# A change to a kernel

A Trainium2 kernel in Tile. Each change is traced through the code before it is run; then its result is given, and at the end why.

## The inputs

From the reference program:

~~~python
D_MODEL = 1024
BATCH = 1
SEQ = 1024
DEPTH = 1
MEM_TOKENS = 256
S5_WIDTH = D_MODEL // 4
S5_GROUP_CH = 16
S5_GROUPS = S5_WIDTH // S5_GROUP_CH
S5_STATE = 64
S5_MAX_RE = -1e-4
S5_DT_MIN = 1e-3
S5_DT_MAX = 1e-1
MLA_HEADS = 8
MLA_NOPE_DIM = 64
MLA_ROPE_DIM = 32
MLA_QK_DIM = MLA_NOPE_DIM + MLA_ROPE_DIM
MLA_V_DIM = 64
MLA_Q_RANK = D_MODEL // 4
MLA_KV_RANK = D_MODEL // 4
ROPE_THETA = 10000.0
Q_BLOCK = 128
XATTN_HEADS = 4
XATTN_HEAD_DIM = D_MODEL // XATTN_HEADS
MLP_HIDDEN = 4 * D_MODEL
LN_EPS = 1e-5
RMS_EPS = 1e-6
NEG_INF = -1e30
POS_OFFSET_MAX = 4096
DN_ALPHA = (2.0 * DEPTH) ** 0.25
DN_BETA = (8.0 * DEPTH) ** -0.25
IN_S5 = S5_WIDTH
IN_Q = MLA_Q_RANK
IN_KV = MLA_KV_RANK
IN_KR = MLA_ROPE_DIM
IN_GATE = 2 * D_MODEL
IN_WIDTH = IN_S5 + IN_Q + IN_KV + IN_KR + IN_GATE
kernel_name = "hybrid_s5_mla_gated_deepnorm_layer"
_first_inputs = setup_inputs
_narrow_inputs = setup_inputs
~~~

The reference program's inputs, by name, type and shape:

~~~text
x: float32 [1, 1024, 1024]
mem: float32 [1, 256, 1024]
positions: int32 [1, 1024]
ln_in_g: float32 [1024]
ln_in_b: float32 [1024]
w_in: float32 [1, 1024, 2848]
s5_lam_re: float32 [1, 16, 64]
s5_lam_im: float32 [1, 16, 64]
s5_log_dt: float32 [1, 16]
s5_b_re: float32 [1, 16, 64, 16]
s5_b_im: float32 [1, 16, 64, 16]
s5_c_re: float32 [1, 16, 16, 64]
s5_c_im: float32 [1, 16, 16, 64]
s5_d: float32 [1, 256]
w_glu: float32 [1, 256, 2048]
q_norm_g: float32 [1, 256]
w_uq: float32 [1, 256, 768]
kv_norm_g: float32 [1, 256]
w_ukv: float32 [1, 256, 1024]
w_oa: float32 [1, 512, 1024]
w_o: float32 [1, 1024, 1024]
ln1_g: float32 [1, 1024]
ln1_b: float32 [1, 1024]
w_xq: float32 [1, 1024, 1024]
w_xk: float32 [1, 1024, 1024]
w_xv: float32 [1, 1024, 1024]
w_xo: float32 [1, 1024, 1024]
ln2_g: float32 [1, 1024]
ln2_b: float32 [1, 1024]
w_up: float32 [1, 1024, 4096]
w_down: float32 [1, 4096, 1024]
ln3_g: float32 [1, 1024]
ln3_b: float32 [1, 1024]
~~~

## The kernel

This version passes the check below. Parts that the changes do not touch are left out, as marked.

~~~python
import math
from contextlib import ExitStack
import numpy as np
import concourse.bass as bass
import concourse.tile as tile
from concourse import mybir
F32 = mybir.dt.float32
FR = mybir.dt.float32r
BF = mybir.dt.bfloat16
I32 = mybir.dt.int32
AF = mybir.ActivationFunctionType
ALU = mybir.AluOpType
AX = mybir.AxisListType
T = 1024
D = 1024
NT = 8
G, PST, H = 16, 64, 16
ALPHA = 2.0 ** 0.25
LN_EPS = 1e-5
RMS_EPS = 1e-6
C_ID, C_DELTA, C_INV = 0, 128, 144
C_W = 160
S_LR, S_LI, S_DT, S_D, S_BR, S_BI, S_CR, S_CI = 0, 8, 16, 24, 40, 168, 296, 424
S_W = 552
V_LNIN, V_LN1, V_LN2, V_QG, V_KG = 0, 16, 32, 48, 50
V_W = 52
INV = (1.0, 0.5623413324356079, 0.3162277638912201, 0.17782793939113617, 0.10000000149011612, 0.05623413249850273,
# ... lines 28 to 31 left out
class ByK:
    def __init__(self, slots):
        self.s = slots
    def get(self, k, t0, n):
        return self.s[k][0][:, t0:t0 + n], self.s[k][1][:, t0:t0 + n]
class ByHalf:
    def __init__(self, halves):
        self.s = halves
    def get(self, k, t0, n):
        h, l = self.s[t0 // 512][k // 2]
        o = (k % 2) * 512 + t0 % 512
        return h[:, o:o + n], l[:, o:o + n]
class K:
    def __init__(self, tc, ctx, a):
        self.tc, self.nc, self.a = tc, tc.nc, a
        self.pool = ctx.enter_context(tc.tile_pool(name="sb", bufs=1))
        self.ps = ctx.enter_context(tc.tile_pool(name="ps", bufs=1, space=bass.MemoryType.PSUM))
        self.dr = ctx.enter_context(tc.tile_pool(name="dr", bufs=1, space=bass.MemoryType.DRAM))
        self.n = 0
    NB = {"a": 31, "w": 8, "raw": 2, "x": 8, "t": 4, "ps1": 4, "ps2": 2}
    def nm(self, s):
        self.n += 1
        return f"{s}{self.n}"
    def slot(self, tag="a"):
        return self.pool.tile([128, 1024], F32, tag=tag, bufs=self.NB[tag], name=self.nm("s" + tag))
    def half(self):
        return self.pool.tile([128, 512], F32, tag="t", bufs=self.NB["t"], name=self.nm("t"))
    def small(self, shape, dt=F32, tag=None, bufs=1):
        n = self.nm("c")
        return self.pool.tile(shape, dt, tag=tag or n, bufs=bufs, name=n)
    def bank(self):
        return self.ps.tile([128, 512], F32, tag="ps1", bufs=self.NB["ps1"], name=self.nm("b"))
    def bank2(self):
        return self.ps.tile([128, 1024], F32, tag="ps2", bufs=self.NB["ps2"], name=self.nm("bb"))
    def split_w(self, src, cols=1024, tag="w"):
        nc = self.nc
        if cols <= 512:
            z = self.slot(tag)
            hi, lo = z[:, 0:512], z[:, 512:1024]
        else:
            hi, lo = self.slot(tag), self.slot(tag)
        raw = self.slot("raw")
        nc.sync.dma_start(raw[:, :cols], src)
        nc.scalar.copy(hi[:, :cols].bitcast(FR), raw[:, :cols])
        nc.gpsimd.tensor_sub(lo[:, :cols].bitcast(FR), raw[:, :cols], hi[:, :cols])
        return hi, lo
    def mm3(self, out, A, B, start, stop):
        mm = self.nc.tensor.matmul
        mm(out, A[0].bitcast(FR), B[0].bitcast(FR), start=start, stop=False)
        mm(out, A[0].bitcast(FR), B[1].bitcast(FR), start=False, stop=False)
        mm(out, A[1].bitcast(FR), B[0].bitcast(FR), start=False, stop=stop)
    def rsqrt(self, v, n):
        nc = self.nc
        y = self.small([128, 8], tag="nwy", bufs=2)[:, :n]
        t = self.small([128, 8], tag="nwt", bufs=2)[:, :n]
        yi, vi = y.bitcast(I32), v.bitcast(I32)
        nc.vector.tensor_scalar(yi, vi, 1, None, op0=ALU.logical_shift_right)
        nc.vector.tensor_scalar(yi, yi, -1, 0x5F3759DF, op0=ALU.mult, op1=ALU.add)
        for _ in range(3):
            nc.vector.tensor_mul(t, y, y)
            nc.vector.scalar_tensor_tensor(t, t, -0.5, v, op0=ALU.mult, op1=ALU.mult)
            nc.vector.scalar_tensor_tensor(y, t, 1.5, y, op0=ALU.add, op1=ALU.mult)
        return y
    def ln_stats(self, tiles):
        nc = self.nc
        n = len(tiles)
        mv = self.small([128, 8, 2], tag="mv", bufs=2)
        for i, x in enumerate(tiles):
            st = self.small([128, 2, 6], tag="bst", bufs=4)
            nc.vector.bn_stats(st[:, 0, :], x[:, 0:512])
            nc.vector.bn_stats(st[:, 1, :], x[:, 512:1024])
            nc.vector.bn_aggr(mv[:, i, :], st)
        v = self.small([128, 8], tag="lnv", bufs=2)[:, :n]
        nc.vector.tensor_scalar(v, mv[:, :n, 1], LN_EPS, None, op0=ALU.add)
        y = self.rsqrt(v, n)
        for i, x in enumerate(tiles):
            nc.vector.tensor_scalar(x, x, mv[:, i, 0:1], y[:, i:i + 1], op0=ALU.subtract, op1=ALU.mult)
        return mv, y
    def to_feature(self, tiles, nk, scale, bias, dst):
        nc = self.nc
        for k in range(nk):
            b = self.bank()
            for j, x in enumerate(tiles):
                nc.tensor.transpose(b[:, j * 128:(j + 1) * 128], x[:, k * 128:(k + 1) * 128], self.ident)
            hi, lo = dst(k)
            t = self.half()
            for z in (hi.bitcast(FR), t):
                if bias is None:
                    nc.scalar.activation(z, b, AF.Copy, scale=scale[:, k:k + 1])
                else:
                    nc.scalar.activation(z, b, AF.Identity, scale=scale[:, k:k + 1], bias=bias[:, k:k + 1])
            (nc.gpsimd if k % 3 == 2 else nc.vector).tensor_sub(lo.bitcast(FR), t, hi)
    def ln_T(self, tiles, voff, dst):
        self.to_feature(tiles, 8, self.vec[:, voff:voff + 8], self.vec[:, voff + 8:voff + 16], dst)
    def ln_half(self, tiles, voff):
        sl = [(self.slot(), self.slot()) for _ in range(4)]
        def dst(k):
            o = (k % 2) * 512
            return sl[k // 2][0][:, o:o + 512], sl[k // 2][1][:, o:o + 512]
        self.ln_T(tiles, voff, dst)
        return sl
    def residual(self, tiles, i):
        nc = self.nc
        gb = []
        for j in range(2):
            t = self.slot("w")
            nc.sync.dma_start(t, self.a["lnrow"][2 * i + j:2 * i + j + 1, :].broadcast_to([128, 1024]))
            nc.scalar.mul(t, t, ALPHA)
            gb.append(t)
        for x in tiles:
            nc.vector.tensor_mul(x, x, gb[0])
            nc.gpsimd.tensor_add(x, x, gb[1])
    def ws_gemm(self, src, KT, rhs, halves, epi, W=None):
        hi, lo = W or self.split_w(src, KT * 128)
        for hf in halves:
            b = self.bank()
            for k in range(KT):
                w = (hi[:, k * 128:(k + 1) * 128], lo[:, k * 128:(k + 1) * 128])
                self.mm3(b, w, rhs(k, hf), k == 0, k == KT - 1)
            epi(hf, b)
    def accumulate(self, acc, lhs, wsrc, kps, whole=False):
        nc = self.nc
        def load(nh):
            return [self.split_w(wsrc[kp, nh].rearrange("p k n -> p (k n)")) for kp in kps]
        def one(t, nh, W):
            b = self.bank()
            for i, kp in enumerate(kps):
                for j in range(2):
                    w = (W[i][0][:, j * 512:(j + 1) * 512], W[i][1][:, j * 512:(j + 1) * 512])
                    self.mm3(b, lhs(2 * kp + j, t), w, i == 0 and j == 0, i == len(kps) - 1 and j == 1)
            v = acc[t][:, nh * 512:(nh + 1) * 512]
            nc.vector.tensor_add(v, b, v)
        if whole:
            W = [load(0), load(1)]
# ... lines 166 to 168 left out
        else:
            for nh in range(2):
                W = load(nh)
                for t in range(NT):
                    one(t, nh, W)
    def exp_small(self, x, n, tmp):
        nc = self.nc
        V = nc.vector
        k, r, p, e = tmp
        V.tensor_scalar(x, x, -175.0, 100.0, op0=ALU.max, op1=ALU.min)
        V.tensor_scalar(k, x, 1.4426950408889634, 12582912.0, op0=ALU.mult, op1=ALU.add)
        V.tensor_scalar(k, k, 12582912.0, None, op0=ALU.subtract)
# ... lines 181 to 187 left out
        V.tensor_scalar(p, p, 1.0, None, op0=ALU.add)
        V.tensor_scalar(e, k, 0.5, 12582912.0, op0=ALU.mult, op1=ALU.add)
        V.tensor_scalar(e, e, 12582912.0, None, op0=ALU.subtract)
# ... lines 191 to 197 left out
    def sincos(self, s, c, x, tmp):
        V = self.nc.vector
        q, p, m = tmp
        V.tensor_scalar(q, x, INV2PI, 12582912.0, op0=ALU.mult, op1=ALU.add)
        V.tensor_scalar(q, q, 12582912.0, None, op0=ALU.subtract)
        for c0 in PIO2:
            V.scalar_tensor_tensor(x, q, -c0, x, op0=ALU.mult, op1=ALU.add)
        V.tensor_scalar(m, q, 0.25, 12582912.0, op0=ALU.mult, op1=ALU.add)
        V.tensor_scalar(m, m, 12582912.0, None, op0=ALU.subtract)
# ... lines 207 to 213 left out
        V.scalar_tensor_tensor(s, p, 1.0, x, op0=ALU.add, op1=ALU.mult)
# ... lines 215 to 219 left out
        V.tensor_scalar(c, p, 1.0, None, op0=ALU.add)
        V.tensor_scalar(p, q, -1.0, None, op0=ALU.mult)
        V.tensor_tensor(p, p, q, op=ALU.max)
        V.tensor_scalar(m, p, -1.0, 2.0, op0=ALU.mult, op1=ALU.add)
        V.tensor_mul(q, q, m)
        V.tensor_scalar(m, m, 1.0, None, op0=ALU.subtract)
# ... lines 226 to 231 left out
    def cmul(self, E, or_, oi, ar, ai, br, bi, t):
        E.tensor_mul(or_, ar, br)
        E.tensor_mul(t, ai, bi)
        E.tensor_sub(or_, or_, t)
        E.tensor_mul(oi, ar, bi)
        E.tensor_mul(t, ai, br)
        E.tensor_add(oi, oi, t)
def body(tc, ctx, a, dbg=None):
    k_ = K(tc, ctx, a)
    nc = tc.nc
    V, A, PE, GP = nc.vector, nc.scalar, nc.tensor, nc.gpsimd
    cst = k_.small([128, C_W])
    nc.sync.dma_start(cst, a["cst"])
    X = []
    for t in range(4):
        x = k_.slot("x")
        nc.sync.dma_start(x, a["x"][t * 128:(t + 1) * 128, :])
        X.append(x)
    vec = k_.small([128, V_W])
    nc.sync.dma_start(vec, a["vec"])
    k_.vec = vec
    ident = cst[:, C_ID:C_ID + 128]
    k_.ident = ident
    cb = k_.small([128, 256], BF)
    nc.sync.dma_start(cb, a["cstb"])
    idb, maskb = cb[:, 0:128], cb[:, 128:256]
    h0 = ByK([(k_.slot(), k_.slot()) for _ in range(8)])
    mv0 = k_.small([128, 8])
    rs0 = k_.small([128, 8])
    Wc = []
    for hf in range(2):
        if hf == 1:
            X = []
            for t in range(4, 8):
                x = k_.slot("x")
                nc.sync.dma_start(x, a["x"][t * 128:(t + 1) * 128, :])
                X.append(x)
        mv, y = k_.ln_stats(X)
        V.tensor_copy(mv0[:, hf * 4:hf * 4 + 4], mv[:, 0:4, 0])
        V.tensor_copy(rs0[:, hf * 4:hf * 4 + 4], y)
        if hf == 0:
            for kp in range(4):
                Wc.append(k_.split_w(a["w_c"][kp].rearrange("p k n -> p (k n)")))
        k_.ln_T(X, V_LNIN, lambda k: h0.get(k, hf * 512, 512))
    Wu = []
    for i in range(3):
        n = 3 if i < 2 else 2
        Wu.append(k_.split_w(a["w_u"][:, 3 * i:3 * i + n, :].rearrange("p k n -> p (k n)"), n * 288))
    cT = ByK([(k_.slot(), k_.slot()) for _ in range(4)])
    def c_gemm(hf):
        ts_ = range(4)
        b2 = [k_.bank2(), k_.bank2()]
        bs = [b2[t // 2][:, (t % 2) * 512:(t % 2 + 1) * 512] for t in ts_]
        for k in range(8):
# ... lines 286 to 290 left out
        tl = [xs[t // 2][:, (t % 2) * 512:(t % 2 + 1) * 512] for t in ts_]
        sq = k_.small([128, 8], tag="rmss", bufs=2)
        for t in ts_:
            (V.tensor_copy if t % 2 else A.copy)(tl[t], bs[t])
        for t in ts_:
            junk = k_.half()
            for i in range(2):
                A.activation(junk[:, i * 256:(i + 1) * 256], tl[t][:, i * 256:(i + 1) * 256], AF.Square,
                             accum_out=sq[:, 2 * t + i:2 * t + i + 1])
        V.tensor_scalar(sq, sq, 1.0 / 256, RMS_EPS, op0=ALU.mult, op1=ALU.add)
        y = k_.rsqrt(sq, 8)
        for t in ts_:
            for i in range(2):
                z = tl[t][:, i * 256:(i + 1) * 256]
                V.tensor_scalar(z, z, y[:, 2 * t + i:2 * t + i + 1], None, op0=ALU.mult)
        return tl
    def c_T(hf, tl):
        k_.to_feature(tl, 4, vec[:, V_QG:V_QG + 4], None, lambda k: cT.get(k, hf * 512, 512))
# ... lines 309 to 316 left out
    for s in range(8):
# ... lines 318 to 320 left out
        for k in range(8):
            w = Wu[k // 3]
            c = (k % 3) * 288
            wv = (w[0][:, c:c + 288], w[1][:, c:c + 288])
            st = tuple(z.rearrange("p (c s) -> p s c", s=8)[:, s, :] for z in h0.get(k, 0, 1024))
            k_.mm3(b[:, 0:288], st, wv, k == 0, k == 7)
        for q in range(2):
            A.copy(Uc[q].rearrange("p (g s h) -> p g s h", s=8, h=16)[:, :, 7 - s, :],
# ... lines 329 to 333 left out
    def s5t(n):
        o = off[0]
        off[0] += 8 * n
        return s5[:, o:o + 8 * n].rearrange("p (a b) -> p a b", b=8)
    posi = k_.small([128, 16], I32)
    nc.sync.dma_start(posi, a["pos"])
    posf = k_.small([128, 16])
    V.tensor_copy(posf, posi)
    sc = k_.slot()
# ... lines 343 to 350 left out
    k_.exp_small(dt, 8, e4)
    V.tensor_scalar(lr, lr, -1e-4, None, op0=ALU.min)
    V.tensor_mul(ang[:, 256:264], li, dt)
    mag = sm[:, 4, :]
# ... lines 355 to 367 left out
    V.tensor_add(den, den, t8)
    V.reciprocal(den, den)
    V.tensor_scalar(nr, apr[:, 1, :], 1.0, None, op0=ALU.subtract)
    V.tensor_mul(fr, nr, lr)
# ... lines 372 to 382 left out
    def v3(off):
        return s5[:, off:off + 128].rearrange("p (g h) -> p g h", h=16)
    br, bi, cr, ci = v3(S_BR), v3(S_BI), v3(S_CR), v3(S_CI)
    bbt = tmp
# ... lines 387 to 392 left out
    def pw(z, lo):
        return z[:, lo:lo + 8, :].rearrange("p w g -> p g w").unsqueeze(3).broadcast_to([128, 8, 8, 16])
    def bh(z):
        return z.unsqueeze(2).broadcast_to([128, 8, 8, 16])
    g4r, g4i, o4r, o4i = w4(Gr), w4(Gi), w4(Or), w4(Oi)
    GP.tensor_mul(g4r, pw(apr, 0), bh(bbr))
    V.tensor_mul(t4, pw(api, 0), bh(bbi))
    V.tensor_sub(g4r, g4r, t4)
    GP.tensor_mul(g4i, pw(apr, 0), bh(bbi))
    V.tensor_mul(t4, pw(api, 0), bh(bbr))
    V.tensor_add(g4i, g4i, t4)
    GP.tensor_mul(o4r, pw(apr, 1), bh(cr))
    V.tensor_mul(t4, pw(api, 1), bh(ci))
    V.tensor_sub(o4r, o4r, t4)
    GP.tensor_mul(o4i, pw(apr, 1), bh(ci))
    V.tensor_mul(t4, pw(api, 1), bh(cr))
    V.scalar_tensor_tensor(o4i, o4i, -1.0, t4, op0=ALU.mult, op1=ALU.subtract)
    nci = bt_
    V.tensor_scalar(nci, ci, -1.0, None, op0=ALU.mult)
    d_ga = k_.dr.tile([8, 128, 1024], F32, name="d_ga")
    d_ms = k_.dr.tile([8, 128, 1024], F32, name="d_ms")
    r0_ = lambda k, hf: h0.get(k, hf * 512, 512)
    def ga_gemm(m):
        def epi(hf, b):
            t = k_.half()
            A.activation(t, b, AF.Sigmoid)
            nc.sync.dma_start(d_ga[m, :, hf * 512:(hf + 1) * 512], t)
        k_.ws_gemm(a["w_ga"][m].rearrange("p k n -> p (k n)"), 8, r0_, (0, 1), epi)
# ... lines 421 to 423 left out
    for (src_, dst_) in ((Gr, Gmr), (Gi, Gmi)):
        for q in range(2):
            b = k_.bank()
            for j in range(4):
                gp = 4 * q + j
                PE.transpose(b[:, j * 128:(j + 1) * 128], src_[:, gp * 128:(gp + 1) * 128], ident)
            A.copy(dst_[:, q * 512:(q + 1) * 512], b)
    kb = [k_.bank(), k_.bank()]
    for g in range(G):
        two, gp = g % 2, g // 2
        r0 = two * 64
        o = kb[two][:, gp * 16:(gp + 1) * 16]
        PE.matmul(o, Gr[r0:r0 + 64, gp * 128:(gp + 1) * 128], cr[r0:r0 + 64, gp, :], start=True, stop=False)
        PE.matmul(o, Gi[r0:r0 + 64, gp * 128:(gp + 1) * 128], nci[r0:r0 + 64, gp, :], start=False, stop=True)
    Ko = k_.half()
    dd = k_.half()
# ... lines 440 to 445 left out
    for z in Tt:
        GP.memset(z, 0.0)
    for t in range(8):
        n = 16 * (t + 1)
# ... lines 450 to 457 left out
    V.tensor_tensor(kta, kx, cs, op=ALU.mult)
    V.tensor_tensor(ktb, kx, sn, op=ALU.mult)
# ... lines 460 to 462 left out
    for q in range(2):
        b = k_.bank()
        for j in range(4):
            PE.transpose(b[0:96, j * 128:(j + 1) * 128], krs[:, 4 * q + j, :], ident)
        bv = b[64:96].rearrange("p (s c) -> p s c", s=4)
        hv, lv = (z.rearrange("p (c s) -> p s c", s=8)[64:96, 4 * q:4 * q + 4, :] for z in krT)
# ... lines 469 to 471 left out
    for q in range(4):
        b = k_.bank()
        for j in range(4):
            g = 4 * q + j
            PE.transpose(b[:, j * 128:(j + 1) * 128], Uc[g // 8][:, (g % 8) * 128:(g % 8 + 1) * 128], ident)
        A.copy(Ug[q // 2][:, (q % 2) * 512:(q % 2 + 1) * 512], b)
    ug = lambda g: Ug[g // 8][:, (g % 8) * 128:(g % 8 + 1) * 128]
    Xr, Xi = k_.slot("x"), k_.slot("x")
    for (Xs, Gm) in ((Xr, Gmr), (Xi, Gmi)):
        x3 = Xs.rearrange("p (g c) -> p g c", c=128)
        V.memset(x3[:, :, 0:1], 0.0)
        for q in range(2):
            b = k_.bank()
            for j in range(4):
                gp = 4 * q + j
                for two in range(2):
                    PE.matmul(b[two * 64:two * 64 + 64, j * 128:(j + 1) * 128],
                              Gm[:, gp * 128 + two * 64:gp * 128 + two * 64 + 64], ug(2 * gp + two), start=True, stop=True)
            A.copy(x3[:, 4 * q:4 * q + 4, 1:128], b.rearrange("p (g c) -> p g c", c=128)[:, :, 0:127])
    sct = [k_.slot("x"), k_.slot("x")]
    v4 = lambda z: z.rearrange("p (g b j) -> p g b j", b=16, j=8)
    xr4, xi4 = v4(Xr), v4(Xi)
    def cmac(dr, di, ar, ai, br_, bi_, ts, shape):
        V.tensor_tensor(ts[0], ar, br_, op=ALU.mult)
        V.tensor_tensor(ts[1], ai, bi_, op=ALU.mult)
        V.tensor_tensor(ts[2], ar, bi_, op=ALU.mult)
        V.tensor_tensor(ts[3], ai, br_, op=ALU.mult)
        V.tensor_sub(ts[0], ts[0], ts[1])
        V.tensor_add(ts[2], ts[2], ts[3])
        V.tensor_add(dr, dr, ts[0])
        V.tensor_add(di, di, ts[2])
    a8r, a8i = apr[:, 8, :], api[:, 8, :]
    ts = [sct[0][:, i * 128:(i + 1) * 128].rearrange("p (g b) -> p g b", b=16) for i in range(4)]
    e16 = lambda z: z.unsqueeze(2).broadcast_to([128, 8, 16])
    for j in range(1, 8):
        cmac(xr4[:, :, :, j], xi4[:, :, :, j], e16(a8r), e16(a8i), xr4[:, :, :, j - 1], xi4[:, :, :, j - 1], ts, None)
    pr = s5t(8)
    pi = s5t(8)
    V.tensor_copy(pr[:, 0, :], a8r)
    V.tensor_copy(pi[:, 0, :], a8i)
    tq = sct[0][:, 512:544].rearrange("p (a b) -> p a b", b=8)
    for n in (1, 2, 4):
        k_.cmul(V, pr[:, n:2 * n, :], pi[:, n:2 * n, :], pr[:, 0:n, :], pi[:, 0:n, :],
                pr[:, n - 1:n, :].broadcast_to([128, n, 8]), pi[:, n - 1:n, :].broadcast_to([128, n, 8]), tq[:, 0:n, :])
    sqr = s5t(4)
    sqi = s5t(4)
    V.tensor_copy(sqr[:, 0, :], pr[:, 7, :])
    V.tensor_copy(sqi[:, 0, :], pi[:, 7, :])
    for n in range(1, 4):
        k_.cmul(V, sqr[:, n, :], sqi[:, n, :], sqr[:, n - 1, :], sqi[:, n - 1, :], sqr[:, n - 1, :], sqi[:, n - 1, :], tq[:, 0, :])
    for n in range(4):
        d = 1 << n
        w = 16 - d
        ew = lambda z: z[:, n, :].unsqueeze(2).broadcast_to([128, 8, w])
        cmac(xr4[:, :, d:, 7], xi4[:, :, d:, 7], ew(sqr), ew(sqi), xr4[:, :, :w, 7], xi4[:, :, :w, 7],
             [z[:, :, 0:w] for z in ts], None)
    sh = [128, 8, 15, 7]
    eb = lambda z: z[:, :, 0:15, 7].unsqueeze(3).broadcast_to(sh)
    pb = lambda z: z[:, 0:7, :].rearrange("p w g -> p g w").unsqueeze(2).broadcast_to(sh)
    s4 = [v4(z)[:, :, 0:15, 0:7] for z in sct]
    for (X_, y1, y2, op) in ((xr4, xr4, xi4, ALU.subtract), (xi4, xi4, xr4, ALU.add)):
        V.tensor_tensor(s4[0], pb(pr), eb(y1), op=ALU.mult)
        GP.tensor_tensor(s4[1], pb(pi), eb(y2), op=ALU.mult)
        V.tensor_tensor(s4[0], s4[0], s4[1], op=op)
        V.tensor_add(X_[:, :, 1:, 0:7], X_[:, :, 1:, 0:7], s4[0])
    for m in range(3, 7):
        ga_gemm(m)
    Yt = [k_.slot("x"), k_.slot("x")]
    for q in range(2):
        for two in range(2):
            b = k_.bank()
            r0 = two * 64
            for j in range(4):
                gp = 4 * q + j
                g = 2 * gp + two
                o = b[:, j * 128:(j + 1) * 128]
                PE.matmul(o, ug(g), Tt[q].rearrange("p (t g h) -> p g t h", t=8, h=16)[:, g % 8], start=True, stop=False)
                PE.matmul(o, Xr[r0:r0 + 64, gp * 128:(gp + 1) * 128], Or[r0:r0 + 64, gp * 128:(gp + 1) * 128], start=False, stop=False)
                PE.matmul(o, Xi[r0:r0 + 64, gp * 128:(gp + 1) * 128], Oi[r0:r0 + 64, gp * 128:(gp + 1) * 128], start=False, stop=True)
            A.activation(Yt[q].rearrange("p (t j two h) -> p two j t h", t=8, two=2, h=16)[:, two],
                         b.rearrange("p (g t h) -> p g t h", t=8, h=16), AF.Gelu)
    ga_gemm(7)
    yT = ByK([(k_.slot(), k_.slot()) for _ in range(2)])
    for q in range(2):
        y4 = Yt[q].rearrange("p (t n) -> p t n", t=8)
        for z in range(2):
            b = k_.bank()
            for j in range(4):
                PE.transpose(b[:, j * 128:(j + 1) * 128], y4[:, 4 * z + j], ident)
            bv = b.rearrange("p (t c) -> p t c", t=4)
            hv, lv = (w.rearrange("p (c t) -> p t c", t=8)[:, 4 * z:4 * z + 4, :] for w in yT.s[q])
            A.copy(hv.bitcast(FR), bv)
            V.tensor_sub(lv.bitcast(FR), bv, hv)
    for m in range(8):
        Wg = k_.split_w(a["w_gs"][m].rearrange("p k n -> p (k n)"))
        Wl = k_.split_w(a["w_glu"][m], 512)
        for hf in range(2):
            st = {}
            k_.ws_gemm(None, 8, r0_, (hf,), lambda _, b: st.__setitem__("g", b), W=Wg)
            tg, tb = k_.half(), k_.half()
            A.activation(tg, st["g"], AF.Sigmoid)
            ry = lambda k, h_: yT.get(k, h_ * 512, 512)
            k_.ws_gemm(None, 2, ry, (hf,), lambda _, b: st.__setitem__("b", b), W=(Wl[0][:, 256:512], Wl[1][:, 256:512]))
            A.activation(tb, st["b"], AF.Sigmoid)
            k_.ws_gemm(None, 2, ry, (hf,), lambda _, b: st.__setitem__("a", b), W=(Wl[0][:, 0:256], Wl[1][:, 0:256]))
            V.tensor_mul(tb, st["a"], tb)
            GP.tensor_mul(tb, tb, tg)
            nc.sync.dma_start(d_ms[m, :, hf * 512:(hf + 1) * 512], tb)
    SC = 96 ** -0.5
    VV = [k_.slot() for _ in range(4)]
    Q = [[k_.slot() for _ in range(4)] for _ in range(2)]
    for z in (cos_t, sin_t):
        V.tensor_scalar(z[:, 0:128], z[:, 0:128], SC, None, op0=ALU.mult)
    def v_gemm(h4):
        Wv = k_.split_w(a["w_v"][h4], 512)
        for t in range(8):
            b = k_.bank()
            for k in range(2):
                k_.mm3(b[:, 0:256], cT.get(2 + k, t * 128, 128),
                       (Wv[0][:, k * 256:(k + 1) * 256], Wv[1][:, k * 256:(k + 1) * 256]), k == 0, k == 1)
            vv = VV[t // 2][:, (t % 2) * 512:(t % 2 + 1) * 512].rearrange("p (h z d) -> p h z d", h=4, z=2)
            bv = b[:, 0:256].rearrange("p (h d) -> p h d", h=4)
            A.copy(vv[:, :, 0, :].bitcast(FR), bv)
            V.tensor_sub(vv[:, :, 1, :].bitcast(FR), bv, vv[:, :, 0, :])
    def q_gemm(h4):
        Wq = k_.split_w(a["w_q"][h4], 768)
        for t in range(8):
            b = k_.bank()
            for k in range(2):
                k_.mm3(b[:, 0:384], cT.get(k, t * 128, 128),
                       (Wq[0][:, k * 384:(k + 1) * 384], Wq[1][:, k * 384:(k + 1) * 384]), k == 0, k == 1)
            qv = Q[h4][t // 2][:, (t % 2) * 384:(t % 2 + 1) * 384].rearrange("p (h d) -> p h d", h=4)
            bv = b[:, 0:384].rearrange("p (h d) -> p h d", h=4)
            A.mul(qv[:, :, 0:64], bv[:, :, 0:64], SC)
            shp = [128, 4, 2, 16]
            cs = cos_t[:, t * 16:(t + 1) * 16].unsqueeze(1).unsqueeze(1).broadcast_to(shp)
            sn = sin_t[:, t * 16:(t + 1) * 16].unsqueeze(1).unsqueeze(1).broadcast_to(shp)
            rt = k_.half()
            ta, tb = (rt[:, i * 128:(i + 1) * 128].rearrange("p (h a f) -> p h a f", h=4, a=2) for i in range(2))
            bx = bv[:, :, 64:96].rearrange("p h (a f) -> p h a f", a=2)
            V.tensor_tensor(ta, bx, cs, op=ALU.mult)
            V.tensor_tensor(tb, bx, sn, op=ALU.mult)
            V.tensor_sub(qv[:, :, 64:80], ta[:, :, 0, :], tb[:, :, 1, :])
            V.tensor_add(qv[:, :, 80:96], ta[:, :, 1, :], tb[:, :, 0, :])
    kT, qTs, oT, Ps = {}, {}, [], {}
    def k_gemm(pair):
        for p in range(2):
            kT[2 * pair + p] = (k_.slot(), k_.slot())
            for z in range(2):
                GP.tensor_scalar(kT[2 * pair + p][z][64:96, :].bitcast(FR), krT[z][64:96, :], 1.0, 1.0,
                                 op0=ALU.mult, op1=ALU.mult)
        def epik(hf, b):
            for p in range(2):
                hi, lo = (z[0:64, hf * 512:(hf + 1) * 512] for z in kT[2 * pair + p])
                src = b[p * 64:p * 64 + 64, :]
                A.copy(hi.bitcast(FR), src)
                V.tensor_sub(lo.bitcast(FR), src, hi)
        k_.ws_gemm(None, 2, lambda k, hf: cT.get(2 + k, hf * 512, 512), (0, 1), epik,
                   W=tuple(z[:, pair * 256:(pair + 1) * 256] for z in Wk))
    def q_prep(h):
        qTs[h] = (k_.slot(), k_.slot())
        for g in range(2):
            b = k_.bank()
            for j in range(4):
                t = 4 * g + j
                c = (t % 2) * 384 + (h % 4) * 96
                PE.transpose(b[0:96, j * 128:(j + 1) * 128], Q[h // 4][t // 2][:, c:c + 96], ident)
            hi, lo = (z[0:96, g * 512:(g + 1) * 512] for z in qTs[h])
            A.copy(hi.bitcast(FR), b[0:96, :])
            V.tensor_sub(lo.bitcast(FR), b[0:96, :], hi)
    def scores(h, g):
        P = Ps[h, g] = []
        for j in range(4):
            i = 4 * g + j
            nk = 128 * (i + 1)
            if g == 0:
                if j % 2 == 0:
                    s4 = k_.bank2()
                s2 = s4[:, (j % 2) * 512:(j % 2 + 1) * 512]
            else:
                s2 = k_.bank2()
            for n0 in range(0, nk, 512):
                n = min(512, nk - n0)
                qh, ql = (z[0:96, i * 128:(i + 1) * 128].bitcast(FR) for z in qTs[h])
                kh, kl = (z[0:96, n0:n0 + n].bitcast(FR) for z in kT[h])
                PE.matmul(s2[:, n0:n0 + n], qh, kh, start=True, stop=False)
                if n0 + n == nk:
                    PE.matmul(s2[:, nk - 128:nk], idb, maskb, start=False, stop=False)
                PE.matmul(s2[:, n0:n0 + n], qh, kl, start=False, stop=False)
                PE.matmul(s2[:, n0:n0 + n], ql, kh, start=False, stop=True)
            st = k_.small([128, 4], tag="sst", bufs=6)
            V.tensor_reduce(st[:, 1:2], s2[:, 0:nk], axis=AX.X, op=ALU.max, negate=True)
            pt = k_.slot("x")
            A.activation(pt[:, 0:nk], s2[:, 0:nk], AF.Exp, bias=st[:, 1:2], accum_out=st[:, 2:3])
            V.reciprocal(st[:, 3:4], st[:, 2:3])
            GP.tensor_scalar(pt[:, 0:nk], pt[:, 0:nk], st[:, 3:4], 1.0, op0=ALU.mult, op1=ALU.mult)
            P.append(pt)
            yield
    def values(h, g, tag):
        P = Ps.pop((h, g))
        p = h % 2
        if g == 0 and p == 0:
            oT.append((k_.slot(), k_.slot()))
        po = k_.bank()
        nkt = 4 * g + 4
        last = None
        for kt in [0] + list(range(max(1, 4 * g), nkt)) + list(range(1, 4 * g)):
            j0 = max(0, kt - 4 * g)
            c0 = j0 * 128
            b = k_.bank()
            for j in range(j0, 4):
                PE.transpose(b[:, j * 128:(j + 1) * 128], P[j][:, kt * 128:(kt + 1) * 128], ident)
            PT = k_.slot(tag)
            hi, lo = PT[:, c0:512], PT[:, 512 + c0:1024]
            A.copy(hi.bitcast(FR), b[:, c0:512])
            V.tensor_sub(lo.bitcast(FR), b[:, c0:512], hi)
            c = (kt % 2) * 512 + (h % 4) * 128
            v = VV[kt // 2][:, c:c + 128].bitcast(FR)
            PE.matmul(po[:, c0:512], v, hi.bitcast(FR), start=(kt == 0), stop=False)
            if kt == 0:
                last = (v, lo.bitcast(FR))
            else:
                PE.matmul(po[:, c0:512], v, lo.bitcast(FR), start=False, stop=False)
            yield
        PE.matmul(po, last[0], last[1], start=False, stop=True)
        t, o = k_.half(), k_.half()
        A.copy(t[0:64, :], po[64:128, :])
        rr = slice(p * 64, p * 64 + 64)
        V.tensor_add(o[rr, :], po[0:64, :], t[0:64, :])
        hi, lo = (z[rr, g * 512:(g + 1) * 512] for z in oT[-1])
        GP.tensor_scalar(hi.bitcast(FR), o[rr, :], 1.0, 1.0, op0=ALU.mult, op1=ALU.mult)
        GP.tensor_sub(lo.bitcast(FR), o[rr, :], hi)
    v_gemm(0)
    q_gemm(0)
    Wk = k_.split_w(a["w_k"])
    k_gemm(0)
    q_gemm(1)
    units = [(h, g) for h in range(8) for g in range(2)]
    def front(h, g):
        if g == 0:
            if h % 2 == 0 and h:
                k_gemm(h // 2)
            q_prep(h)
        return scores(h, g)
    def drain(*gens):
        gens = [x for x in gens if x]
        while gens:
            for x in list(gens):
                for _ in range(2 if len(gens) > 1 and x is gens[-1] else 1):
                    if next(x, "end") == "end" and x in gens:
                        gens.remove(x)
    drain(front(0, 0))
    for i, (h, g) in enumerate(units):
        nxt = front(*units[i + 1]) if i + 1 < len(units) else None
        if (h, g) == (4, 0):
            v_gemm(1)
        drain(nxt, values(h, g, "w" if i < len(units) - 3 else "a"))
        if i == len(units) - 4:
            d_g = k_.dr.tile([1, 16], F32, name="d_g")
            gate = nc.sync.dma_start(d_g, oT[-1][0][0:1, 0:16])
    oT = ByK(oT)
    ctx.enter_context(tc.issue_after(getattr(gate, "ins", gate)))
    mg = []
    for m in range(8):
        W = k_.split_w(a["w_oa"][m].rearrange("p k n -> p (k n)"), 512)
        ga, ms = k_.slot("w"), k_.slot("w")
        nc.sync.dma_start(ga, d_ga[m])
        nc.sync.dma_start(ms, d_ms[m])
        hi, lo = k_.slot(), k_.slot()
        def epi(hf, b):
            s_ = slice(hf * 512, (hf + 1) * 512)
            V.tensor_mul(ga[:, s_], b, ga[:, s_])
            GP.tensor_add(ga[:, s_], ga[:, s_], ms[:, s_])
            A.copy(hi[:, s_].bitcast(FR), ga[:, s_])
            V.tensor_sub(lo[:, s_].bitcast(FR), ga[:, s_], hi[:, s_])
        k_.ws_gemm(None, 4, lambda k, hf: oT.get(k, hf * 512, 512), (0, 1), epi, W=W)
        mg.append((hi, lo))
    mg = ByK(mg)
    R = []
    for t in range(8):
        x = k_.slot("x")
        nc.sync.dma_start(x, a["x"][t * 128:(t + 1) * 128, :])
        V.tensor_scalar(x, x, mv0[:, t:t + 1], rs0[:, t:t + 1], op0=ALU.subtract, op1=ALU.mult)
        R.append(x)
    k_.residual(R, 0)
    for kg in range(2):
        k_.accumulate(R, lambda k, t: mg.get(k, t * 128, 128), a["w_o"], [2 * kg, 2 * kg + 1])
    h1 = []
    for hf in range(2):
        k_.ln_stats(R[4 * hf:4 * hf + 4])
        h1.append(k_.ln_half(R[4 * hf:4 * hf + 4], V_LN1))
    h1 = ByHalf(h1)
    M = [k_.slot("w") for _ in range(2)]
    for i in range(2):
        nc.sync.dma_start(M[i], a["mem"][i * 128:(i + 1) * 128, :])
    mT = [(k_.slot(), k_.slot()) for _ in range(2)]
    for k2 in range(4):
        b = k_.bank()
        for j in range(2):
            for i in range(2):
                c = (2 * k2 + j) * 128
                PE.transpose(b[:, j * 256 + i * 128:j * 256 + (i + 1) * 128], M[i][:, c:c + 128], ident)
        hi, lo = (z[:, (k2 % 2) * 512:(k2 % 2 + 1) * 512] for z in mT[k2 // 2])
        A.copy(hi.bitcast(FR), b)
        V.tensor_sub(lo.bitcast(FR), b, hi)
    mk = lambda k: tuple(z[:, (k % 4) * 256:(k % 4 + 1) * 256] for z in mT[k // 4])
    xk = [(k_.slot(), k_.slot()) for _ in range(2)]
    for m in range(8):
        W = k_.split_w(a["w_xk"][m].rearrange("p k n -> p (k n)"))
        b = k_.bank()
        for k in range(8):
            k_.mm3(b[:, 0:256], tuple(z[:, k * 128:(k + 1) * 128] for z in W), mk(k), k == 0, k == 7)
        hi, lo = (z[:, (m % 4) * 256:(m % 4 + 1) * 256] for z in xk[m // 4])
        A.copy(hi.bitcast(FR), b[:, 0:256])
        V.tensor_sub(lo.bitcast(FR), b[:, 0:256], hi)
    xv = [(k_.slot(), k_.slot()) for _ in range(2)]
    for nh in range(2):
        bs = [k_.bank(), k_.bank()]
        for kp in range(4):
            W = k_.split_w(a["w_xv"][kp, nh].rearrange("p k n -> p (k n)"))
            for i in range(2):
                for j in range(2):
                    k = 2 * kp + j
                    k_.mm3(bs[i], tuple(z[:, i * 128:(i + 1) * 128] for z in mk(k)),
                           tuple(z[:, j * 512:(j + 1) * 512] for z in W), k == 0, k == 7)
        for i in range(2):
            hi, lo = (z[:, nh * 512:(nh + 1) * 512] for z in xv[i])
            A.copy(hi.bitcast(FR), bs[i])
            V.tensor_sub(lo.bitcast(FR), bs[i], hi)
    k_.residual(R, 1)
    def xq_gemm(hf, hd):
        sl = (k_.slot(), k_.slot())
        for d in range(2):
            def epi(_, b):
                hi, lo = (z[:, d * 512:(d + 1) * 512] for z in sl)
                A.copy(hi.bitcast(FR), b)
                V.tensor_sub(lo.bitcast(FR), b, hi)
            k_.ws_gemm(a["w_xq"][2 * hd + d].rearrange("p k n -> p (k n)"), 8,
                       lambda k, h_: h1.get(k, h_ * 512, 512), (hf,), epi)
        return sl
    XS = 256 ** -0.5
    def xscores(hd, q):
        P = k_.slot()
        for j2 in range(2):
            b = k_.bank2()
            for j in range(2):
                for d in range(2):
                    m = 2 * hd + d
# ... lines 820 to 822 left out
            bv = b.rearrange("p (j n) -> p j n", j=2)[:, :, 0:256]
            st = k_.small([128, 4, 2], tag="xst", bufs=4)
            V.tensor_reduce(st[:, 0, :], bv, axis=AX.X, op=ALU.max)
            V.tensor_scalar(st[:, 1, :], st[:, 0, :], -XS, None, op0=ALU.mult)
            for j in range(2):
                pv = P[:, (2 * j2 + j) * 256:(2 * j2 + j + 1) * 256]
                A.activation(pv, bv[:, j, :], AF.Exp, scale=XS, bias=st[:, 1, j:j + 1], accum_out=st[:, 2, j:j + 1])
            V.reciprocal(st[:, 3, :], st[:, 2, :])
            for j in range(2):
                pv = P[:, (2 * j2 + j) * 256:(2 * j2 + j + 1) * 256]
                GP.tensor_scalar(pv, pv, st[:, 3, j:j + 1], 1.0, op0=ALU.mult, op1=ALU.mult)
        return P
    def xvalues(hd, P):
        PT = []
        for kt in range(2):
            b = k_.bank()
            for j in range(4):
                PE.transpose(b[:, j * 128:(j + 1) * 128], P[:, j * 256 + kt * 128:j * 256 + (kt + 1) * 128], ident)
            z = k_.slot()
            A.copy(z[:, 0:512].bitcast(FR), b)
            V.tensor_sub(z[:, 512:1024].bitcast(FR), b, z[:, 0:512])
            PT.append((z[:, 0:512], z[:, 512:1024]))
        sl = (k_.slot(), k_.slot())
        for d in range(2):
# ... lines 847 to 852 left out
            V.tensor_sub(lo.bitcast(FR), b, hi)
        return sl
    xu = [(hf, hd) for hf in range(2) for hd in range(4)]
    xq = {(0, hd): xq_gemm(0, hd) for hd in range(4)}
    xq[1, 0] = xq_gemm(1, 0)
    ox = [[], []]
    nxt = xscores(0, xq.pop((0, 0)))
    for i, (hf, hd) in enumerate(xu):
        cur = nxt
        if hf == 0 and hd < 3:
            xq[1, hd + 1] = xq_gemm(1, hd + 1)
        if i + 1 < 8:
            nxt = xscores(xu[i + 1][1], xq.pop(xu[i + 1]))
        ox[hf].append(xvalues(hd, cur))
    ox = ByHalf(ox)
    for kg in range(2):
        k_.accumulate(R, lambda k, t: ox.get(k, t * 128, 128), a["w_xo"], [2 * kg, 2 * kg + 1])
    h2 = []
    for hf in range(2):
        k_.ln_stats(R[4 * hf:4 * hf + 4])
        h2.append(k_.ln_half(R[4 * hf:4 * hf + 4], V_LN2))
    h2 = ByHalf(h2)
    k_.residual(R, 2)
    for blk in range(8):
        act = [(k_.slot(), k_.slot()) for _ in range(4)]
        def up(m, W, halves):
            hi, lo = act[m % 4]
            def epi(hf, b):
                s_ = slice(hf * 512, (hf + 1) * 512)
                t = k_.half()
                A.activation(t, b, AF.Relu)
                V.tensor_mul(t, t, t)
                V.tensor_copy(hi[:, s_].bitcast(FR), t)
                GP.tensor_sub(lo[:, s_].bitcast(FR), t, hi[:, s_])
            k_.ws_gemm(None, 8, lambda k, hf: h2.get(k, hf * 512, 512), halves, epi, W=W)
        ms_ = range(4 * blk, 4 * blk + 4)
        src = lambda m: a["w_up"][m].rearrange("p k n -> p (k n)")
        if blk == 0:
            W = [k_.split_w(src(m)) for m in ms_]
            for hf in range(2):
                for m in ms_:
                    up(m, W[m % 4], (hf,))
        else:
            for m in ms_:
                up(m, k_.split_w(src(m)), (0, 1))
        av = ByK(act)
        k_.accumulate(R, lambda k, t: av.get(k % 4, t * 128, 128), a["w_dn"], [2 * blk, 2 * blk + 1], whole=blk == 7)
    gb = []
    for j in range(2):
        t = k_.slot("w")
        nc.sync.dma_start(t, a["lnrow"][6 + j:7 + j, :].broadcast_to([128, 1024]))
        gb.append(t)
    for t in range(8):
        k_.ln_stats(R[t:t + 1])
# ... lines 907 to 909 left out
def pack(inp):
# ... lines 911 to 930 left out
    def pg(v):
        return v.reshape(8, 2, 64).transpose(1, 2, 0).reshape(128, 8)
    def pgh(v):
        return v.reshape(8, 2, 64, 16).transpose(1, 2, 0, 3).reshape(128, 128)
    o["s5"] = c(np.concatenate([
        pg(f["s5_lam_re"][0]), pg(f["s5_lam_im"][0]), pg(np.repeat(f["s5_log_dt"][0][:, None], 64, 1)),
        np.tile(f["s5_d"][0].reshape(16, 16).T, (8, 1)),
        pgh(f["s5_b_re"][0]), pgh(f["s5_b_im"][0]),
        pgh(f["s5_c_re"][0].transpose(0, 2, 1)), pgh(f["s5_c_im"][0].transpose(0, 2, 1))], 1))
    def ws(w):
        kk, mm = w.shape
        return c(w.reshape(kk // 128, 128, mm // 128, 128).transpose(2, 1, 0, 3))
    def wm(w):
        kk = w.shape[0]
        return c(w.reshape(kk // 256, 2, 128, 2, 512).transpose(0, 3, 2, 1, 4))
    w = f["w_in"][0]
    o["w_c"] = c(w[:, 256:768].reshape(4, 2, 128, 512).transpose(0, 2, 1, 3))
# ... lines 948 to 953 left out
    o["w_k"] = c(kv[..., :64].reshape(2, 128, 4, 128).transpose(1, 2, 0, 3).reshape(128, 1024))
    o["w_v"] = c(kv[..., 64:].reshape(2, 128, 2, 256).transpose(2, 1, 0, 3).reshape(2, 128, 512))
    o["w_oa"], o["w_xq"], o["w_xk"], o["w_up"] = ws(f["w_oa"][0]), ws(f["w_xq"][0]), ws(f["w_xk"][0]), ws(f["w_up"][0])
    o["w_o"], o["w_xv"], o["w_xo"], o["w_dn"] = wm(f["w_o"][0]), wm(f["w_xv"][0]), wm(f["w_xo"][0]), wm(f["w_down"][0])
    return o
def kernel(**inputs):
    import concourse.bacc as _bacc
    from concourse.bass_utils import run_bass_kernel_spmd as _run
    nc = _bacc.Bacc("TRN2", target_bir_lowering=False, num_devices=1)
    packed = pack(inputs)
    arrays, aps = {}, {}
    for name, arr in packed.items():
        arrays[f"in_{name}_dram"] = arr
        aps[name] = nc.dram_tensor(f"in_{name}_dram", arr.shape, mybir.dt.from_np(arr.dtype), kind="ExternalInput").ap()
    out = nc.dram_tensor("out_0_dram", (T, D), F32, kind="ExternalOutput").ap()
# ... lines 969 to 972 left out
    r = _run(nc, [arrays], core_ids=[0])
    return r.results[0]["out_0_dram"].reshape(1, T, D)
~~~

## The check

Each version is built for the chip and then run in the instruction-level simulator with its race detector on. The run must end, and the outputs must be finite and agree with the reference within bounds. A version can fail by a data race, a semaphore race, a deadlock, NaN or inf, wrong values, a read of memory that it has not written, or a refusal by the build. The simulator fills memory that was never written with NaN and refuses most reads of bytes that still belong to an earlier tile. Tile gives a tile its slot at its first write; tiles of one tag take their slots in the order in which the code first writes them, while other ready work may be reordered; a deadlock over slots is found when the kernel is built.

## Change 1, to the kernel above

~~~diff
--- before.py
+++ after.py
@@ -583,7 +583,7 @@
     for z in (cos_t, sin_t):
         V.tensor_scalar(z[:, 0:128], z[:, 0:128], SC, None, op0=ALU.mult)
     def v_gemm(h4):
-        Wv = k_.split_w(a["w_v"][h4], 512)
+        Wv = Wvs[h4]
         for t in range(8):
             b = k_.bank()
             for k in range(2):
@@ -639,33 +639,33 @@
             hi, lo = (z[0:96, g * 512:(g + 1) * 512] for z in qTs[h])
             A.copy(hi.bitcast(FR), b[0:96, :])
             V.tensor_sub(lo.bitcast(FR), b[0:96, :], hi)
-    def scores(h, g):
-        P = Ps[h, g] = []
-        for j in range(4):
-            i = 4 * g + j
-            nk = 128 * (i + 1)
-            if g == 0:
-                if j % 2 == 0:
-                    s4 = k_.bank2()
-                s2 = s4[:, (j % 2) * 512:(j % 2 + 1) * 512]
+    SORD = (0, 1, 4, 2, 5, 3)
+    def score_tile(h, i, s2, pt):
+        nk = 128 * (i + 1)
+        for n0 in range(0, nk, 512):
+            n = min(512, nk - n0)
+            qh, ql = (z[0:96, i * 128:(i + 1) * 128].bitcast(FR) for z in qTs[h])
+            kh, kl = (z[0:96, n0:n0 + n].bitcast(FR) for z in kT[h])
+            PE.matmul(s2[:, n0:n0 + n], qh, kh, start=True, stop=False)
+            if n0 + n == nk:
+                PE.matmul(s2[:, nk - 128:nk], idb, maskb, start=False, stop=False)
+            PE.matmul(s2[:, n0:n0 + n], qh, kl, start=False, stop=False)
+            PE.matmul(s2[:, n0:n0 + n], ql, kh, start=False, stop=True)
+        st = k_.small([128, 4], tag="sst", bufs=8)
+        V.tensor_reduce(st[:, 1:2], s2[:, 0:nk], axis=AX.X, op=ALU.max, negate=True)
+        A.activation(pt[:, 0:nk], s2[:, 0:nk], AF.Exp, bias=st[:, 1:2], accum_out=st[:, 2:3])
+        V.reciprocal(st[:, 3:4], st[:, 2:3])
+        GP.tensor_scalar(pt[:, 0:nk], pt[:, 0:nk], st[:, 3:4], 1.0, op0=ALU.mult, op1=ALU.mult)
+        Ps[h, i // 4].append(pt)
+    def scores(h):
+        Ps[h, 0], Ps[h, 1] = [], []
+        for step in SORD:
+            if step < 4:
+                score_tile(h, 4 + step, k_.bank2(), k_.slot("x"))
             else:
-                s2 = k_.bank2()
-            for n0 in range(0, nk, 512):
-                n = min(512, nk - n0)
-                qh, ql = (z[0:96, i * 128:(i + 1) * 128].bitcast(FR) for z in qTs[h])
-                kh, kl = (z[0:96, n0:n0 + n].bitcast(FR) for z in kT[h])
-                PE.matmul(s2[:, n0:n0 + n], qh, kh, start=True, stop=False)
-                if n0 + n == nk:
-                    PE.matmul(s2[:, nk - 128:nk], idb, maskb, start=False, stop=False)
-                PE.matmul(s2[:, n0:n0 + n], qh, kl, start=False, stop=False)
-                PE.matmul(s2[:, n0:n0 + n], ql, kh, start=False, stop=True)
-            st = k_.small([128, 4], tag="sst", bufs=6)
-            V.tensor_reduce(st[:, 1:2], s2[:, 0:nk], axis=AX.X, op=ALU.max, negate=True)
-            pt = k_.slot("x")
-            A.activation(pt[:, 0:nk], s2[:, 0:nk], AF.Exp, bias=st[:, 1:2], accum_out=st[:, 2:3])
-            V.reciprocal(st[:, 3:4], st[:, 2:3])
-            GP.tensor_scalar(pt[:, 0:nk], pt[:, 0:nk], st[:, 3:4], 1.0, op0=ALU.mult, op1=ALU.mult)
-            P.append(pt)
+                s2, pt = k_.bank2(), k_.slot("raw")
+                for j in range(2):
+                    score_tile(h, 2 * (step - 4) + j, s2[:, j * 512:(j + 1) * 512], pt[:, j * 512:(j + 1) * 512])
             yield
     def values(h, g, tag):
         P = Ps.pop((h, g))
@@ -701,18 +701,20 @@
         hi, lo = (z[rr, g * 512:(g + 1) * 512] for z in oT[-1])
         GP.tensor_scalar(hi.bitcast(FR), o[rr, :], 1.0, 1.0, op0=ALU.mult, op1=ALU.mult)
         GP.tensor_sub(lo.bitcast(FR), o[rr, :], hi)
+    Wvs = [k_.split_w(a["w_v"][i], 512) for i in range(2)]
     v_gemm(0)
     q_gemm(0)
     Wk = k_.split_w(a["w_k"])
     k_gemm(0)
     q_gemm(1)
-    units = [(h, g) for h in range(8) for g in range(2)]
-    def front(h, g):
-        if g == 0:
-            if h % 2 == 0 and h:
-                k_gemm(h // 2)
-            q_prep(h)
-        return scores(h, g)
+    def front(h):
+        if h % 2 == 0 and h:
+            k_gemm(h // 2)
+        q_prep(h)
+        return scores(h)
+    def both(h):
+        for g in range(2):
+            yield from values(h, g, "w" if h < 7 else "a")
     def drain(*gens):
         gens = [x for x in gens if x]
         while gens:
@@ -720,13 +722,13 @@
                 for _ in range(2 if len(gens) > 1 and x is gens[-1] else 1):
                     if next(x, "end") == "end" and x in gens:
                         gens.remove(x)
-    drain(front(0, 0))
-    for i, (h, g) in enumerate(units):
-        nxt = front(*units[i + 1]) if i + 1 < len(units) else None
-        if (h, g) == (4, 0):
+    drain(front(0))
+    for h in range(8):
+        nxt = front(h + 1) if h < 7 else None
+        if h == 4:
             v_gemm(1)
-        drain(nxt, values(h, g, "w" if i < len(units) - 3 else "a"))
-        if i == len(units) - 4:
+        drain(nxt, both(h))
+        if h == 6:
             d_g = k_.dr.tile([1, 16], F32, name="d_g")
             gate = nc.sync.dma_start(d_g, oT[-1][0][0:1, 0:16])
     oT = ByK(oT)
~~~

### Trace

1. The diff, hunk by hunk.
- `v_gemm`: `Wv = Wvs[h4]` replaces a `split_w` call inside it.
- `scores`: split into `score_tile(h, i, s2, pt)` and a six-step `scores(h)` in the order `SORD = (0, 1, 4, 2, 5, 3)`. It touches tags "x", "raw", "sst" (6 to 8) and "ps2".
- `Wvs`: two `split_w(..., 512)` before `v_gemm(0)`, each one "w" slot and one "raw".
- `units` goes. `front(h)` and `both(h)` work per head, and the PT tag is "w" for h < 7, else "a".
- Main loop: per head, with `v_gemm(1)` at h == 4 and the gate DMA after h == 6.

2. Names first. `Wvs` is assigned before `v_gemm(0)` runs, and the closure looks it up at the call. `Ps[h, 0], Ps[h, 1] = [], []` is set when the scores generator starts, before any `score_tile` appends. `gate` is set at h == 6, before `issue_after`. No printed line still uses `units` or a two-argument `front`.

3. Are the P lists in the order `values` expects? Steps 0, 1, 2, 3 call `score_tile(h, 4 + step, ...)`, so i = 4, 5, 6, 7 and `i // 4` = 1, appended in that relative order. Step 4 gives i = 0, 1 and step 5 gives i = 2, 3, with `i // 4` = 0. Both lists hold j = 0..3 in sequence.

4. Do the 512-wide halves of a "raw" slot cover what is read? For g = 0 and row j, `pt[:, 0:nk]` is written with nk = 128(j + 1), at most 512. In `values(h, 0)`, kt runs 0, 1, 2, 3 with j0 = kt, and P[j] is read at `kt*128:(kt+1)*128` for j >= kt only. First trip: kt = 0 reads columns 0:128 of all four. Last: kt = 3 reads 384:512 of P[3], whose nk is 512. For g = 1, kt = 4..7 reads j >= kt - 4, where nk = 128(j + 5) is at least 128(kt + 1). No unwritten column is read.

5. PSUM. For i < 4, s2 is one 512-column half of a `bank2`, thus exactly one 2 KiB bank. The first matmul has start=True over 0:nk, and the mask matmul accumulates inside that range. The second half's start matmul clears only its own bank, since the Trainium skill on PSUM limits the cleared region to the bank holding the output. For i = 5, n0 = 0 fills 512 columns of one bank and n0 = 512 fills 256 of the next, with the mask at 640:768, inside the second group. Allocation stays 4 + 2·2 = 8 banks. A matmul into half 1 while VectorE reads half 0 meets a different bank.

6. Does "raw", with two buffers, deadlock now that P lives there? Head h holds both slots from its steps 4 and 5 until `values(h, 0)` has transposed them. Run `drain(nxt, both(h))`: pass 1 gives step 0 of h + 1, then kt 0 and 1; pass 2 gives step 1, then kt 2 and 3; pass 3 gives step 4, whose first write wants a raw slot. By then all four transposing trips of g = 0 stand earlier in the code. Step 5 comes in pass 5. The wait is therefore on earlier work only, which needs "ps1" banks and PT slots, not "ps2" or raw.

7. Does any `split_w` fall while both raw slots are held by P? Within the loop `k_gemm` uses the existing `Wk`, `v_gemm(1)` uses `Wvs[1]`, and `q_gemm(1)` is before the first drain. That is the purpose of the hoist. The next raw user is `w_oa`, after `drain(None, both(7))`; it waits on head 7's g = 0 transposes, which depend on no later SP DMA. The wait is finite.

8. "w": `Wvs` 2 slots, Wq 2, Wk 2, second Wq 2, in total 8. Afterwards `Wvs[1]` (1) and `Wk` (2) stay, which leaves five for PT. Each PT is freed by its own two value matmuls, except kt = 0: `last = (v, lo...)` keeps it until the closing matmul. One kept slot plus four rotating suffices. `Wvs[1]` is last read by `v_gemm(1)` at h = 4 and `Wk` by `k_gemm(3)` in `front(6)`, and neither waits on a later "w" tile.

9. "x": head h keeps four g = 1 tiles until `values(h, 1)` is done while head h + 1 takes four more, total 8 of 8. Head h + 2's step 0 is issued only after the drain containing `values(h, 1)` ended. No shortage: the eighth slot is used and a ninth is never asked for early. After the loop, the last four of R's eight tiles follow head 7's release.

10. "a": `front(h + 1)` now precedes both `values(h, 0)` and `values(h, 1)`. All of `scores(h)` was issued by the preceding drain, so the old qT, and for even h + 1 the old kT pair, can free. During h = 2: cT's last four, krT two if they are of this tag (lines left out), VV 4, Q[1] 4, kT 4, qT 2 and oT 4, about 24 of 31. Head 3's `q_prep` is the last reader of Q[0] and precedes that drain. At h = 7: oT 8, VV 4 and rotating PT; this fits too.

11. Is VV overwritten too soon? `v_gemm(1)` runs at h == 4 after the drain of head 3, before `values(4, ...)` starts, because generator bodies are lazy and `front(5)` only calls `q_prep`. Heads 0–3 have read their values; Tile orders the overwrite behind those reads. Indices `(h % 4) * 128` match the second load.

12. Generators: `both` uses `yield from`, giving 4 + 8 yields. With six score steps, pass 6 reaches kt 2 and 3 of g = 1; pass 7 ends `nxt`, then the closing work of `both`. A second `next` on an ended generator returns "end" and the `x in gens` test guards the removal. `Ps.pop((h, 1))` happens after head h's scores ended.

13. "sst" with 8: each st is freed by the GpSimd multiply that reads `st[:, 3:4]`. That waits on pt's slot, which is earlier work (step 6). Two more [128, 4] tiles add 32 bytes of data per partition, perhaps 64 padded. The big tags are 49·4096 + 4·2048 = 208896 bytes against about 212992 usable; the small tiles are not summed here, and the growth is tiny.

14. Engine legality: GpSimd's multiply touches only SBUF pt and st; ScalarE reads PSUM and writes SBUF; the transposes read fp32 SBUF as before. In one raw tile, half 0's multiply and half 1's Exp touch disjoint columns. The gate DMA reads `oT[-1][0][0:1, 0:16]`, written by head 6, p = 0, g = 0 through `rr` = 0:64, columns 0:512. It exists by then.

15. Weighing: no fault was found. The riskiest new access is P in the two "raw" slots; `SORD` placing step 4 third, behind kt = 0..3 of the preceding head, closes it, together with `Wv = Wvs[h4]`. Residual risk lies in the small SBUF growth near the limit and in scheduling over slots. The forecast is that the version passes.

Verdict before the run: it passes the check (chance of passing: 87 in 100).

### Result

The version passed the check.

## Why change 1 passed

A near version deadlocked:

~~~text
DeadlockException: Deadlock detected!
Tile sraw718_4316 (needed by I-4317, InstDMACopy from kernel.py::74) is waiting for a slot of tag 'raw' of pool 'sb' (bufs=2); all of that tag's slots are held by sraw679_4144, sraw697_4222.
Tile bb762_4534 (needed by I-4536, InstMatmult from kernel.py::649) is waiting for a slot of tag 'ps2' of pool 'ps' (bufs=2); all of that tag's slots are held by bb744_4456, bb755_4503.
If the tiles on a line above must be live at the same time, raise bufs= for their tag or give some of them another tag.
  line 971, in kernel: with tile.TileContext(nc) as tc:
~~~

From that version to this one:

~~~diff
--- before.py
+++ after.py
@@ -584,5 +584,5 @@
         V.tensor_scalar(z[:, 0:128], z[:, 0:128], SC, None, op0=ALU.mult)
     def v_gemm(h4):
-        Wv = k_.split_w(a["w_v"][h4], 512)
+        Wv = Wvs[h4]
         for t in range(8):
             b = k_.bank()
@@ -702,4 +702,5 @@
         GP.tensor_scalar(hi.bitcast(FR), o[rr, :], 1.0, 1.0, op0=ALU.mult, op1=ALU.mult)
         GP.tensor_sub(lo.bitcast(FR), o[rr, :], hi)
+    Wvs = [k_.split_w(a["w_v"][i], 512) for i in range(2)]
     v_gemm(0)
     q_gemm(0)
~~~

The weakest place is `v_gemm(1)` at `h == 4`. It stands between `nxt = front(h + 1)` and `drain(nxt, both(h))`, when head 4's P for g = 0 fills both "raw" slots: `s2, pt = k_.bank2(), k_.slot("raw")` ran for steps 4 and 5 in the preceding drain. `Wv = Wvs[h4]`, with `Wvs` loaded before `v_gemm(0)`, keeps a third "raw" request out of that place.

The near version called `split_w` there. The message fits: `sraw718_4316`, needed by `InstDMACopy`, waits for a slot of tag 'raw' with bufs=2, held by `sraw679_4144` and `sraw697_4222`. These are head 4's two P tiles: counting the names that `nm` gives, back from 718 through `front(5)` and the preceding drain, step 5 takes 697 and step 4 takes 679. Only the transposes in `values(4, 0)` release them. Those need "ps1" banks that the code first writes after `v_gemm(1)`'s banks, whose matmuls need `Wv`, which needs that raw tile: a cycle. The 'ps2' line is likely a consequence; the message does not name its chain.

The deciding rule, from the code and the stated slot order: one tag's tiles are first written in code order, so a release that needs a slot queued behind the tiles of the waiting load's users cannot come first. Tile found the cycle at build, so nothing reached a chip.

The trace in hindsight. The forecast was right. Step 7 decided it: it asked whether any `split_w` falls while P holds both raw slots, and closed it with `Wvs[1]`. Step 6 covers the other side: kt 0 to 3 of the preceding head precede step 4 in passes 1 to 2.

Recounted and agreeing: 8 "w" slots then five left, 8 of 8 "x", 24 "a" slots at h = 2, 12 yields, 208896 bytes.

The pass settles step 13's doubt about space and step 10's about "a" slots in the build; step 10 left krT's tag open, since it depends on a left-out line, and step 13 left the small tiles unsummed.

To carry over. When a change parks long-lived tiles in a small tag that loads also use, find every load of that tag placed between the parking and the releasing reads, and check whether the releasing instructions need slots queued behind that load's users.
